# A change to a kernel

A Trainium2 kernel in raw Bass. Each change is traced through the code before it is run; then its result is given, and at the end why.

## The inputs

From the reference program:

~~~python
D_MODEL = 1024
BATCH = 1
SEQ = 256
DEPTH = 2
HEAD_DIM = 64
N_Q_A = 16
N_KV_A = 2
GROUP_A = N_Q_A // N_KV_A
WINDOW = 128
BLOCK = 128
N_H_B = 16
ROT_DIM = HEAD_DIM // 4
ROPE_THETA = 500000.0
D_FF = -(-8 * D_MODEL // (3 * 256)) * 256
N_MIXERS = 2
N_A = (DEPTH + 1) // 2
N_B = DEPTH // 2
QKV_A = (N_Q_A + 2 * N_KV_A) * HEAD_DIM
QKV_B = 3 * N_H_B * HEAD_DIM
EPS = 1e-6
DEPTH_2 = 1
D_MIX = D_MODEL
D_A = D_MIX // 2
D_B = D_MIX - D_A
N_HEADS_A = 8
HEAD_DIM_A = D_A // N_HEADS_A
N_GROUPS_B = 8
GROUP_DIM_B = D_B // N_GROUPS_B
CHUNK = 128
CONV_WIDTH = 31
D_IN = 2 * D_A + 2 * D_B
D_FF_2 = -(-8 * D_MODEL // (3 * 256)) * 256
N_MOD = 6
_drawn_inputs = setup_inputs
def setup_inputs(seed=0):
    out = dict(first_inputs(seed))
    for name, value in second_inputs(seed + 1).items():
        if name != "x":
            out[name + "_2"] = value
    return out
def setup_inputs(seed=0):
    import zlib
    import numpy as np
    out = dict(_drawn_inputs(seed))
    spreads = {}
    factors = {'ada_b': 3.793,
     'norm1_g': 4.121,
     'q_norm_a': 8.0,
     'k_norm_a': 8.0,
     'sinks_a': 6.178,
     'b_in_2': 6.057,
     'a_ln_g_2': 18.811,
     'a_ln_b_2': 43.473,
     'b_conv_b_2': 4.953,
     'b_gn_g_2': 7.866,
     'b_gn_b_2': 40.211,
     'out_norm_a_g_2': 3.547,
     'out_norm_b_g_2': 2.994,
     'a_spatial_b_2': 4.201,
     'norm2_g_2': 4.137,
     'ada_f_b_2': 2.717}
    for name, (base, spread) in spreads.items():
        noise = np.random.default_rng([zlib.crc32(name.encode()), seed]).standard_normal(out[name].shape)
        drawn = base * np.exp(spread * noise) if base else spread * noise
        out[name] = __import__('jax').numpy.asarray(drawn.astype(out[name].dtype))
    for name, factor in factors.items():
        out[name] = (out[name] * factor).astype(out[name].dtype)
    return out
~~~

## The kernel

This version passes the check below. Parts that the changes do not touch are left out, as marked.

~~~python
from contextlib import ExitStack
import numpy as np
import concourse.bass as bass
from concourse import mybir
F32 = mybir.dt.float32
F32R = mybir.dt.float32r
BF16 = mybir.dt.bfloat16
I32 = mybir.dt.int32
ALU = mybir.AluOpType
ACT = mybir.ActivationFunctionType
AX_X = mybir.AxisListType.X
P = 128
D = 1024
T = 256
KT = D // P
# ... lines 16 to 39 left out
U0 = starts(UNITS)
# ... lines 41 to 49 left out
QA_GROUPS = [[0], [1, 2, 3, 4], [5, 6, 7, 8]]
# ... lines 51 to 88 left out
    for base in (0, HD):
# ... lines 90 to 99 left out
    for base in (0, HD):
# ... lines 101 to 122 left out
def build(nc, a, out):
    ctx = ExitStack()
    with ctx:
        def sb(name, shape, dt=F32, stack=ctx):
            return stack.enter_context(nc.sbuf_tensor(name, shape, dt))
        def ps(name, shape):
            return ctx.enter_context(nc.psum_tensor(name, shape, F32))
        def sem(name):
            return ctx.enter_context(nc.semaphore(name))
        RAW = sb("RAW", [P, 4, 2048])
        WH = sb("WH", [P, 4, 2048], F32R)
        WL = sb("WL", [P, 4, 2048], F32R)
        ADA = sb("ADA", [P, 2, 4, 512])
        ACC = sb("ACC", [P, 2, 512])
        X = sb("X", [P, KT, T])
        XH = sb("XH", [P, KT, T], F32R)
        XL = sb("XL", [P, KT, T], F32R)
        TMP = sb("TMP", [P, KT, T])
        CONST = sb("CONST", [P, K_W])
        VC = sb("VC", [P, N_ROWS])
        MOD = sb("MOD", [P, 160])
        COND = sb("COND", [P, 2 * KT])
# ... lines 145 to 150 stand in the diff
        s1 = ExitStack()
        with s1:
            VROWS = sb("VROWS", [P, ROW_TILES, P], F32, s1)
            CROWS = sb("CROWS", [2 * KT, P], F32, s1)
            CTMP = sb("CTMP", [P, T_W], F32, s1)
            POSI = sb("POSI", [P, T], I32, s1)
            ANG = sb("ANG", [P, 4, T], F32, s1)
            COS = sb("COS", [P, T], F32, s1)
            SIN = sb("SIN", [P, T], F32, s1)
# ... lines 160 to 214 left out
        M = ps("M", [P, 8, T])
        AUX = ps("AUX", [P, 8, T])
# ... lines 217 to 223 left out
        def cc(i):
            return CONST[:, K0["cols"] + i:K0["cols"] + i + 1]
        def vc(name, i, n=1):
            return VC[:, COL[name] + i:COL[name] + i + n]
        def mod(layer, chunk, i, n=1):
            at = layer * 48 + chunk * 8 + i
            return MOD[:, at:at + n]
        IDENT, ROTM, BLK, ONES, TNEG, ONEG = (kc(n) for n in ("ident", "rot", "blk", "ones", "tneg", "oneg"))
        XTOK = TMP[:, :, :].rearrange("p (m a) t -> p m (a t)", m=2)
        landed = [sem(f"landed{i}") for i in range(4)]
        h_ready, l_ready, w_used, bank_done = sem("h_ready"), sem("l_ready"), sem("w_used"), sem("bank_done")
# ... lines 235 to 241 stand in the diff
        crows_in, const_in, early_rows_in, late_rows_in, x_in, pos_in, misc_in = (
            sem(n) for n in ("crows_in", "const_in", "early_rows_in", "late_rows_in", "x_in", "pos_in", "misc_in"))
        c_turned, cond_ready, rows_turned, vc_ready, x_turned = (sem(n) for n in ("c_turned", "cond_ready", "rows_turned", "vc_ready", "x_turned"))
        masks_ready, ang_v, ang_s, trig_ready, sink_ready, gain_ready = (
            sem(n) for n in ("masks_ready", "ang_v", "ang_s", "trig_ready", "sink_ready", "gain_ready"))
        qa_sq, qa_gain, qa_ssq, qa_std, qa_rs, qa_spread, qa_n, qa_rot, qa_c, qa_t2, qa_q, ks_t, ks_ready, v_turn, v_turned, va_ready = (
            sem(n) for n in ("qa_sq", "qa_gain", "qa_ssq", "qa_std", "qa_rs", "qa_spread", "qa_n", "qa_rot", "qa_c", "qa_t2", "qa_q", "ks_t", "ks_ready", "v_turn", "v_turned", "va_ready"))
        sa_s, sa_m, sa_mr, sa_nm, sa_d, sa_p, sa_e, sa_t, sa_r, sa_pn, sa_tr, sa_ptc, sa_o = (
            sem(n) for n in ("sa_s", "sa_m", "sa_mr", "sa_nm", "sa_d", "sa_p", "sa_e", "sa_t", "sa_r", "sa_pn", "sa_tr", "sa_ptc", "sa_o"))
        qb_ev, sb_z, sb_zp, sb_az, sb_ex, sb_ln, sb_sp, sb_e, sb_a, sb_o = (
            sem(n) for n in ("qb_ev", "sb_z", "sb_zp", "sb_az", "sb_ex", "sb_ln", "sb_sp", "sb_e", "sb_a", "sb_o"))
        mx_in, mx_tril, mx_wt_t, mx_wt, mx_pad, mx_sg, mx_y0, cv_c, dg_ready, dg_used, cv_ready, ug_ready = (
            sem(n) for n in ("mx_in", "mx_tril", "mx_wt_t", "mx_wt", "mx_pad", "mx_sg", "mx_y0", "cv_c", "dg_ready", "dg_used", "cv_ready", "ug_ready"))
        v_x, v_g, v_mu, v_c, v_s2, v_sd, v_rs, v_n, v_b = (sem(n) for n in ("v_x", "v_g", "v_mu", "v_c", "v_s2", "v_sd", "v_rs", "v_n", "v_b"))
        gn_mu, gn_c, gn_sq, gn_var, gn_std, gn_rs, gn_spread, gn_n, yb_ready = (
            sem(n) for n in ("gn_mu", "gn_c", "gn_sq", "gn_var", "gn_std", "gn_rs", "gn_spread", "gn_n", "yb_ready"))
        sp_done, ya_t, ya_ready = sem("sp_done"), sem("ya_t"), sem("ya_ready")
        on_sq, on_ssq, on_std, on_rs, on_spread, on_t = (sem(n) for n in ("on_sq", "on_ssq", "on_std", "on_rs", "on_spread", "on_t"))
        xo_ready, o_turned, o_copied, o_stored = (sem(n) for n in ("xo_ready", "o_turned", "o_copied", "o_stored"))
# ... lines 261 to 294 left out
        def _(sp):
# ... lines 296 to 298 left out
            def ada_load(src, col, b, i=0, halves=(0, 1)):
                if not isinstance(col, int):
                    col = sp.snap(col)
                for h in halves:
# ... lines 303 to 306 left out
                    sp.dma_start(ADA[:, h, :, :], src[:, 4 * h:4 * h + 4, bass.ds(col, 512)]).then_inc(a_landed[h], 16)
# ... lines 308 to 314 left out
            def load_square(base, k, src, col, half=None):
                unit_free(base, k)
                s, t0 = slot(base, k), 4 * (k % 2 if half is None else half)
                for q in range(2):
                    sp.dma_start(RAW[:, s, 1024 * q:1024 * q + 1024].rearrange("p (t n) -> p t n", t=2),
                                 src[:, t0 + 2 * q:t0 + 2 * q + 2, col:col + 512]).then_inc(landed[s], 16)
            def load_gate_up(layer, base, k, col, i=0):
# ... lines 322 to 324 left out
                sp.dma_start(view[:, :, 0:256], gate_src[layer][:, t0:t0 + 4, bass.ds(col, 256)]).then_inc(landed[s], 16)
                sp.dma_start(view[:, :, 256:512], up_src[layer][:, t0:t0 + 4, bass.ds(col, 256)]).then_inc(landed[s], 16)
# ... lines 327 to 333 left out
            def feed_forward(layer):
                base, (b0, steps) = U0[f"gu{layer}"], GU_BLOCKS[layer]
                def step(i, before, first):
                    b = b0 + before
                    for k in range(4):
                        load_gate_up(layer, base + 4 * before, k, i * 512 + (512 * before + 256 * (k // 2)), i)
                        if k % 2 == 1:
                            col = i * 512 + 512 * (first % 12 + b - first)
# ... lines 342 to 401 left out
                sp.dma_start(out[0, m * P:(m + 1) * P, :], OUT[:, m, :]).then_inc(o_stored, 16)
            sp.wait_ge(o_stored, 32)
        @block.gpsimd
        def _(pool):
            pool.wait_ge(x_in, 16)
            pool.dma_start(CTMP[:, :], a["temp"]).then_inc(misc_in, 16)
# ... lines 408 to 413 stand in the diff
            for e in range(2):
                pool.dma_start(BSB[HD * e:HD * e + HD, :, :],
                               a["a_spatial_b_2"][0].rearrange("(j e) t -> e j t", e=2)[e].partition_broadcast(HD)).then_inc(mx_in, 16)
# ... lines 417 to 422 stand in the diff
            act.dma_start(POSI[:, :], a["positions"][0].partition_broadcast(P)).then_inc(pos_in, 16)
            def high(base, k, i=0):
                s = slot(base, k)
                act.wait_ge(landed[s], landed_by(base, k, i))
                if base + k >= 4:
                    act.wait_ge(w_used, base + k - 3 + 4 * i)
                act.activation(WH[:, s, :], RAW[:, s, :], ACT.Copy).then_inc(h_ready, 1)
            def wait_tile(stage, group, n, last_unit):
                if n < 2:
                    act.wait_ge(bank_done, BD[stage] + group + 1)
                else:
                    act.wait_ge(w_used, last_unit + 1)
            def norm(n, before=None):
                act.preload_act_table(ACT.Sqrt)
                for j in range(KT):
                    act.wait_ge(x_ready, KT * n + j + 1)
                    act.activation(TMP[:, j, :], X[:, j, :], ACT.Square).then_inc(sq_ready, 1)
                act.wait_ge(ssq_ready, n + 1)
                act.activation(STD[:, :], AUX[:, 0, 0:2], ACT.Sqrt, bias=cc(C_EPS)).then_inc(std_ready, 1)
                if before is not None:
                    before()
                for j in range(KT):
                    act.wait_ge(t_ready, KT * n + j + 1)
                    shift = mod(n // 2, 3 * (n % 2), j)
                    if n == 6:
                        act.activation(XO[:, j, :], TMP[:, j, :], ACT.Identity, bias=shift).then_inc(xo_ready, 1)
                    else:
                        act.activation(XH[:, j, :], TMP[:, j, :], ACT.Identity, bias=shift).then_inc(hh_ready, 1)
            def feed_forward(layer):
                base, m0, td = U0[f"gu{layer}"], FT * layer, BD[f"gu{layer}"]
                def gates(i, g):
                    for n in range(2):
                        act.wait_ge(bank_done, i * 2 + td + g + 1)
                        act.activation(TMP[:, 2 * g + n, :], M[:, 4 * g + n, :], ACT.Silu).then_inc(silu_ready, 1)
                def product_highs(i, g):
                    for n in range(2):
                        act.wait_ge(midf_ready, i * 4 + m0 + 2 * g + n + 1)
                        act.activation(MHF[:, bass.ds((i * 4 + 2 * g + n) * T, T)], TMP[:, 4 + 2 * g + n, :], ACT.Copy).then_inc(midh_ready, 1)
# ... lines 461 to 491 left out
            act.activation(COND[:, :], AUX[:, 0, 0:2 * KT], ACT.Silu).then_inc(cond_ready, 1)
# ... lines 493 to 499 left out
            for j in range(KT):
                act.wait_ge(x_turned, j // 2 + 1)
                act.activation(X[:, j, :], M[:, j, :], ACT.Copy).then_inc(x_ready, 1)
# ... lines 503 to 508 left out
            def qa_take(i):
                if i == 0:
                    act.wait_ge(w_used, 1)
# ... lines 512 to 515 left out
                act.activation(QSQ[:, i % 2, :], M[:, QA_PRODUCT[i], :], ACT.Square).then_inc(qa_sq, 1)
# ... lines 517 to 521 left out
                act.activation(rows, M[:, QA_PRODUCT[i], :], ACT.Copy, scale=gain).then_inc(qa_gain, 1)
            def qa_roots(g):
                n = len(QA_GROUPS[g])
                act.wait_ge(qa_ssq, QA_GROUPS[g][-1] + 1)
                act.activation(QSTD[:, g, 0:4 * n], AUX[:, 2 * (g % 2), 0:4 * n], ACT.Sqrt, bias=cc(C_EPS)).then_inc(qa_std, 1)
            act.wait_ge(gain_ready, 1)
            qa_take(0)
            act.activation(VTURN[:, :], M[:, 1, :], ACT.Copy).then_inc(v_turn, 1)
            qa_roots(0)
            act.wait_ge(v_turned, 1)
            act.activation(VA[:, :, :], M[:, 1, :].rearrange("p (m d) -> p m d", m=2), ACT.Copy).then_inc(va_ready, 1)
# ... lines 533 to 536 left out
            act.activation(KS[:, :], AUX[:, 4, :], ACT.Copy).then_inc(ks_ready, 1)
# ... lines 538 to 568 left out
            for b in range(8):
# ... lines 570 to 579 left out
                act.activation(XH[:, b, :], AUX[:, 4, :], ACT.Copy).then_inc(hh_ready, 1)
# ... lines 581 to 584 left out
            def qb_copy(g):
# ... lines 586 to 591 left out
                else:
                    for m in range(2):
                        if m == 0:
                            act.wait_ge(bank_done, BD["qkv_b"] + g + 1)
                        else:
                            act.wait_ge(w_used, base + 2 * g + 2)
# ... lines 598 to 609 left out
            def sb_high(t):
                act.wait_ge(sb_o, 2 * t + 2)
                act.activation((OH if t < 4 else XH)[:, t, :], AUX[:, 0, :], ACT.Copy).then_inc(hh_ready, 1)
# ... lines 613 to 661 left out
            for j in range(4):
                wait_tile("w_in", 0, j, base + 1)
                act.activation(SG[:, j, :], M[:, j, :], ACT.Sigmoid, bias=vc("b_in_2", 12 + j)).then_inc(mx_sg, 1)
# ... lines 665 to 671 left out
            for j in range(4):
                act.wait_ge(gn_c, j + 1)
                act.activation(TMP[:, 4 + j, :], CV[:, j, :], ACT.Square).then_inc(gn_sq, 1)
            act.wait_ge(gn_var, 1)
            act.activation(GSTD[:, :], AUX[:, 5, 0:16], ACT.Sqrt, bias=cc(C_EPS)).then_inc(gn_std, 1)
# ... lines 677 to 691 left out
            for j in range(4):
                act.wait_ge(yb_ready, j + 1)
                act.activation(TMP[:, 4 + j, :], SG[:, j, :], ACT.Square).then_inc(on_sq, 1)
            for j in range(4):
                wait_tile("w_in", 3, j, base + 7)
                act.activation(UG[:, j, :], M[:, 4 + j, :], ACT.Gelu, bias=vc("b_in_2", j)).then_inc(ug_ready, 1)
            def out_norm(turn):
# ... lines 699 to 703 left out
                for j in range(4):
                    act.wait_ge(on_t, 4 * turn + j + 1)
                    act.activation(XH[:, 4 * q + j, :], TMP[:, 4 * q + j, :], ACT.Copy).then_inc(hh_ready, 1)
# ... lines 707 to 709 left out
            for j in range(4):
                act.wait_ge(ya_ready, j + 1)
                act.activation(TMP[:, j, :], UG[:, j, :], ACT.Square).then_inc(on_sq, 1)
# ... lines 713 to 719 left out
        def _(dve):
            GAINS = [("norm1_g", 0), ("norm2_g", 0), ("norm1_g", 8), ("norm2_g", 8), ("norm1_g_2", 0),
                     ("norm2_g_2", 0), ("norm_f_g", 0)]
            def low(base, k, i=0):
                s = slot(base, k)
                dve.wait_ge(h_ready, base + k + 1 + 4 * i)
                dve.tensor_tensor(WL[:, s, :], RAW[:, s, :], WH[:, s, :], ALU.subtract).then_inc(l_ready, 1)
            def ada_sum(b, second, i=0, rows=range(KT)):
                for kt in rows:
                    w = EARLY[b if b < len(EARLY) else 0][:, kt, :]
                    scale = COND[:, KT * second + kt:KT * second + kt + 1]
                    if b < len(EARLY):
                        if kt % 4 == 0:
                            dve.wait_ge(early_landed[b][kt // 4], 16)
                    elif kt % 4 == 0:
                        dve.wait_ge(a_landed[kt // 4], 16 * (b + 1 - len(EARLY)) + 16 * i)
# ... lines 736 to 742 left out
                    else:
                        dve.wait_ge(a_chain, 8 * b + kt + 8 * i)
                        dve.scalar_tensor_tensor(out=acc, in0=w, scalar=scale, in1=acc,
                                                 op0=ALU.mult, op1=ALU.add).then_inc(a_chain, 1)
            def ada_bias(b, i=0):
                dve.wait_ge(acc_red, b + 1 + i)
                at = bass.ds(i * 4 + 4 * b, 4)
                dve.tensor_tensor(MOD[:, at], ADP, VC[:, at], ALU.add).then_inc(mod_ready, 1)
            def wait_tile(stage, group, n, last_unit):
                if n < 2:
                    dve.wait_ge(bank_done, BD[stage] + group + 1)
                else:
                    dve.wait_ge(w_used, last_unit + 1)
            def add_tile(layer, chunk, j, mods):
                if j == 0:
                    dve.wait_ge(mod_ready, mods)
                dve.scalar_tensor_tensor(out=X[:, j, :], in0=M[:, j, :], scalar=mod(layer, chunk, j), in1=X[:, j, :],
                                         op0=ALU.mult, op1=ALU.add).then_inc(x_ready, 1)
            def norm(n):
                dve.wait_ge(mod_ready, MODS_BY_NORM[n])
                if n > 0:
                    dve.wait_ge(t_ready, KT * n)
                if n == 1:
                    dve.wait_ge(vc_ready, ROW_TILES)
                name, at = GAINS[n]
                dve.scalar_tensor_tensor(out=COEF[:, :], in0=mod(n // 2, 3 * (n % 2) + 1, 0, KT), scalar=1.0,
                                         in1=vc(name, at, KT), op0=ALU.add, op1=ALU.mult).then_inc(coef_ready, 1)
                dve.wait_ge(std_ready, n + 1)
                dve.reciprocal(RSTD[:, :], STD[:, :]).then_inc(rstd_ready, 1)
                dve.wait_ge(coef_ready, n + 1)
                dve.wait_ge(rstd_spread, n + 1)
                fill = 3 * (n // 2) + 2 * (n % 2)
                for j in range(KT + 2):
                    if j < KT:
                        dve.scalar_tensor_tensor(out=TMP[:, j, :], in0=X[:, j, :], scalar=COEF[:, j:j + 1], in1=AUX[:, 1, :],
                                                 op0=ALU.mult, op1=ALU.mult).then_inc(t_ready, 1)
                    if j >= 2 and n < 6:
                        q = j - 2
                        dve.wait_ge(hh_ready, KT * fill + q + 1)
                        dve.scalar_tensor_tensor(out=XL[:, q, :], in0=TMP[:, q, :], scalar=mod(n // 2, 3 * (n % 2), q),
                                                 in1=XH[:, q, :], op0=ALU.add, op1=ALU.subtract).then_inc(xin_ready, 1)
# ... lines 784 to 846 left out
            def add_down(layer):
                for j in range(KT):
                    if j < KT - 2:
                        dve.wait_ge(bank_done, BD[f"dn{layer}"] + j // 2 + 1)
                    else:
                        dve.wait_ge(w_used, U0[f"dn{layer}"] + 11)
                    add_tile(layer, 5, j, MODS_BY_DOWN[layer])
            def add_out(stage, layer, g):
                last = U0[stage] + (2 + g if stage == "wo_b" else 2 * g + 1)
                for n in range(4):
                    wait_tile(stage, g, n, last)
# ... lines 858 to 866 left out
            dve.tensor_scalar(A1, A0, float(1 / (2 * np.pi)), ROUND, ALU.mult, ALU.add).then_inc(ang_v, 1)
            dve.wait_ge(ang_v, 3)
            dve.tensor_scalar(A2, A1, -ROUND, None, ALU.add).then_inc(ang_v, 1)
            for q, part in enumerate(two_pi_parts()):
                dve.wait_ge(ang_v, 4 + q)
                src, dst = (A0, A1) if q % 2 == 0 else (A1, A0)
                dve.scalar_tensor_tensor(out=dst, in0=A2, scalar=-part, in1=src, op0=ALU.mult, op1=ALU.add).then_inc(ang_v, 1)
# ... lines 874 to 886 left out
            dve.tensor_scalar(COS[:, :], COS[:, :], cc(C_ROPE), cc(C_KEEP), ALU.mult, ALU.add).then_inc(trig_ready, 1)
# ... lines 888 to 896 left out
            def qa_keys():
                dve.wait_ge(qa_spread, 1)
                dve.tensor_tensor(QN[:, 0, :], QA[:, 8, :], M[:, 2, :], ALU.mult).then_inc(qa_n, 1)
            def qa_rope(i):
# ... lines 901 to 908 left out
                dve.tensor_tensor(QT2[:, i % 2, :], AUX[:, 4, :], SIN[:, :], ALU.mult).then_inc(qa_t2, 1)
            def qa_add(i):
                dve.wait_ge(qa_t2, i + 1)
                dve.tensor_tensor(QA[:, QA_ROWS[i], :], QA[:, QA_ROWS[i], :], QT2[:, i % 2, :], ALU.add).then_inc(qa_q, 1)
# ... lines 913 to 935 left out
            def sa_max(b):
# ... lines 937 to 958 left out
                dve.tensor_tensor(small(2), sink, small(1), ALU.add).then_inc(sa_d, 1)
            def sa_divide(b):
# ... lines 961 to 965 left out
                dve.tensor_tensor(SM[:, p, 4, :], RS_SUM[:, p, :], SM[:, p, 3, :], ALU.add).then_inc(sa_t, 1)
                dve.wait_ge(sa_t, b + 1)
                dve.reciprocal(SM[:, p, 5, :], SM[:, p, 4, :]).then_inc(sa_r, 1)
            def attn_low(fill, b):
                dve.wait_ge(hh_ready, KT * fill + b + 1)
                o = AUX[:, 4, :] if fill == 1 else AUX[:, 0, :]
                high_, low_ = (OH, OL) if fill == 4 and b < 4 else (XH, XL)
                dve.tensor_tensor(low_[:, b, :], o, high_[:, b, :], ALU.subtract).then_inc(xin_ready, 1)
# ... lines 974 to 1000 left out
            def sb_abs(h):
# ... lines 1002 to 1007 left out
                dve.scalar_tensor_tensor(out=AZ[:, h % 3, :], in0=ZP[:, h % 3, :], scalar=-2.0, in1=z,
                                         op0=ALU.mult, op1=ALU.add).then_inc(sb_az, 1)
            def sb_plus(h):
# ... lines 1011 to 1013 left out
                dve.tensor_tensor(SP[:, h % 3, :], ZP[:, h % 3, :], AZ[:, h % 3, :], ALU.add).then_inc(sb_sp, 1)
# ... lines 1015 to 1060 left out
            for j in range(4):
                dve.wait_ge(mx_sg, j + 1)
                wait_tile("w_in", 1, j, base + 3)
                dve.scalar_tensor_tensor(out=Y0[:, j, CONV - 1:], in0=M[:, 4 + j, :], scalar=vc("b_in_2", 8 + j), in1=SG[:, j, :],
                                         op0=ALU.add, op1=ALU.mult).then_inc(mx_y0, 1)
# ... lines 1066 to 1071 left out
            def taps(lo, hi):
                with dve.Fori(lo, hi) as k:
                    for j in range(4):
                        src, w = tap(k, j)
                        dve.wait_ge(cv_c, k * 4 + (j - 3 - 4 * PE_TAPS))
                        dve.scalar_tensor_tensor(out=CV[:, j, :], in0=src, scalar=w, in1=CV[:, j, :],
                                                 op0=ALU.mult, op1=ALU.add).then_inc(cv_c, 1)
            dve.wait_ge(mx_pad, 1)
            dve.wait_ge(mx_y0, 4)
            for j in range(4):
                src, w = tap(PE_TAPS, j)
                dve.tensor_scalar(CV[:, j, :], src, w, vc("b_conv_b_2", j), ALU.mult, ALU.add).then_inc(cv_c, 1)
            taps(PE_TAPS + 1, CONV)
            ada_sum(MIX_BLOCK, 1)
            for j in range(4):
                dve.wait_ge(dg_used, 4 * PE_TAPS - 2 + 2 * (j // 2))
                dve.wait_ge(cv_c, 4 * (CONV - PE_TAPS))
                dve.tensor_tensor(CV[:, j, :], CV[:, j, :], AUX[:, j, :], ALU.add).then_inc(cv_ready, 1)
            for j in range(4):
                dve.wait_ge(gn_mu, j // 2 + 1)
                dve.tensor_tensor(CV[:, j, :], CV[:, j, :], AUX[:, j, :], ALU.subtract).then_inc(gn_c, 1)
            low(U0["w_out"], 0)
            ada_bias(MIX_BLOCK)
            for m in range(2):
                if m == 0:
                    dve.wait_ge(bank_done, BD["w_in"] + 3)
                else:
                    dve.wait_ge(w_used, base + 6)
                dve.tensor_tensor(VX[:, m, :], MB[:, m, :], BV[:, :], ALU.add).then_inc(v_x, 1)
# ... lines 1101 to 1108 left out
            for j in range(4):
                dve.wait_ge(gn_spread, j // 2 + 1)
                dve.tensor_tensor(CV[:, j, :], CV[:, j, :], AUX[:, j, :], ALU.mult).then_inc(gn_n, 1)
# ... lines 1112 to 1118 left out
            for m in range(2):
                dve.wait_ge(v_n, m + 1)
                dve.tensor_tensor(VN[:, m, :], VN[:, m, :], LNB[:, :], ALU.add).then_inc(v_b, 1)
            low(U0["w_out"], 1)
            def out_norm(turn, rows, name):
# ... lines 1124 to 1130 left out
                for j in range(4):
                    dve.wait_ge(hh_ready, KT * 7 + 4 * turn + j + 1)
                    dve.tensor_tensor(XL[:, 4 * q + j, :], TMP[:, 4 * q + j, :], XH[:, 4 * q + j, :], ALU.subtract).then_inc(xin_ready, 1)
            out_norm(0, SG, "out_norm_b_g_2")
            low(U0["w_out"], 2)
            for j in range(4):
                dve.wait_ge(sp_done, j // 2 + 1)
                bias = BSB[:, j, :].unsqueeze(1).to_broadcast([P, 2, P])
                dve.tensor_tensor(TMP[:, j, :].rearrange("p (c t) -> p c t", c=2), AUX[:, j, :].rearrange("p (c t) -> p c t", c=2),
                                  bias, ALU.add).then_inc(ya_t, 1)
            for j in range(4):
                dve.wait_ge(ya_t, j + 1)
                dve.wait_ge(ug_ready, j + 1)
                dve.tensor_tensor(UG[:, j, :], TMP[:, j, :], UG[:, j, :], ALU.mult).then_inc(ya_ready, 1)
            low(U0["w_out"], 3)
            out_norm(1, UG, "out_norm_a_g_2")
            for n in range(4):
                if n < 2:
                    dve.wait_ge(bank_done, BD["w_out"] + 1)
                else:
                    dve.wait_ge(w_used, U0["w_out"] + 3)
# ... lines 1152 to 1154 left out
            norm(6)
        @block.tensor
        def _(pe):
            def three(out_ap, wh, wl, xh, xl, start, stop):
                pe.matmul(out_ap, wh, xh, start=start, stop=False, skip_group_check=True)
                pe.matmul(out_ap, wh, xl, start=False, stop=False, skip_group_check=True)
                return pe.matmul(out_ap, wl, xh, start=False, stop=stop, skip_group_check=True)
            def unit(base, k, i, taus, kts, x_of, first, last, by_rows=None, between=None):
# ... lines 1163 to 1168 stand in the diff
                for at, (q, n) in enumerate(pairs):
                    if by_rows is not None and n == 0:
                        pe.wait_ge(xin_ready, KT * by_rows + kts[q] + 1)
                    tau, col = taus[n]
                    xh, xl = x_of(kts[q])
                    cols = slice(q * width + col, q * width + col + P)
                    ends = last and q == len(kts) - 1
                    mm = three(M[:, tau, :], WH[:, s, cols], WL[:, s, cols], xh, xl,
                               first and q == 0 and tau % 2 == 0, ends)
                    if at == len(pairs) - 1:
                        mm.then_inc(w_used, 1)
                    elif ends and tau % 2 == 1:
                        mm.then_inc(bank_done, 1)
                    if between is not None and q == len(kts) - 1 and n < len(taus) - 1:
                        between[n]()
            def operand(kt):
                return XH[:, kt, :], XL[:, kt, :]
            def group(base, g, st, i=0, fill=None, middle=None, between=None):
                taus = [(4 * st + n, n * P) for n in range(4)]
                unit(base, 2 * g, i, taus, range(0, 4), operand, True, False, fill)
                if fill is not None:
                    pe.wait_ge(xin_ready, KT * fill + KT)
# ... lines 1191 to 1198 stand in the diff
                row = 2048 // len(kts)
                for m in range(2):
                    for q, kt in enumerate(kts):
                        rows = slice(m * P, m * P + P)
                        wh, wl = (w[:, s, q * row + col:q * row + col + width] for w in (WH, WL))
                        start = first and q == 0 and outs[m][1]
                        ends = last and q == len(kts) - 1
                        pe.matmul(outs[m][0], XH[:, kt, rows], wh, start=start, stop=False, skip_group_check=True)
                        pe.matmul(outs[m][0], XL[:, kt, rows], wh, start=False, stop=False, skip_group_check=True)
                        mm = pe.matmul(outs[m][0], XH[:, kt, rows], wl, start=False, stop=ends, skip_group_check=True)
                    if m == 1:
                        mm.then_inc(w_used, 1)
                    elif last and width == 512:
                        mm.then_inc(bank_done, 1)
            def ada_reduce(b, i=0):
                pe.wait_ge(a_chain, 8 * b + 8 + 8 * i)
                if b > 0:
                    pe.wait_ge(mod_ready, b + i)
                for j in range(4):
                    mm = pe.matmul(AUX[:, 6, j:j + 1], ACC[:, acc_slot(b), j * P:(j + 1) * P], cc(C_ONE), start=True, stop=True)
# ... lines 1219 to 1229 stand in the diff
                pe.wait_ge(rstd_ready, n + 1)
                spread(AUX[:, 1, :], RSTD, 0).then_inc(rstd_spread, 1)
            def token_means(sums, squares, columns, first, last):
                n = columns.shape[1]
                for m in range(2):
                    mm = pe.matmul(sums[:, n * m:n * m + n], squares[:, m * P:(m + 1) * P], columns,
                                   start=first and m == 0, stop=last, skip_group_check=True)
                return mm
            def spread(out_ap, columns, at, step=1):
                for m in range(2):
                    col = columns[:, at + step * m:at + step * m + 1]
                    mm = pe.matmul(out_ap[:, m * P:(m + 1) * P], col.to_broadcast([P, out_ap.shape[0]]), IDENT,
                                   start=True, stop=True, skip_group_check=True)
                return mm
# ... lines 1244 to 1250 stand in the diff
                with pe.Fori(1, 5) as i:
                    for g in range(2):
                        pe.wait_ge(midf_ready, i * 4 + m0 + 2 * g - 2)
                        group(base, g, g, i, middle=(lambda: ada_reduce(b0, i)) if g == 1 else None)
                pe.wait_ge(midf_ready, m0 + 18)
                group(base, 10, 0)
                base = U0[f"dn{layer}"]
                def hidden(kt):
                    return MH[:, kt, :], ML[:, kt, :]
# ... lines 1260 to 1266 left out
                down_unit(base, 0, hidden, [4, 5, 6, 7, 0, 1, 2, 3], m0 + 22, True, False)
                down_unit(base, 1, hidden, range(8), None, False, False)
                if 5 in steps:
                    ada_reduce(b0 + 5)
                pe.wait_ge(mid_ready, m0 + 22)
                b0 = DN_BLOCKS[layer]
                with pe.Fori(0, 2) as i:
                    for k in range(2, 6):
                        down_unit(base, k, hidden_at(i, k), range(8), None, False, False, i)
                        if k == 3 and b0 is not None:
# ... lines 1277 to 1286 stand in the diff
                    if set0_free is not None and n == 0:
                        pe.wait_ge(midf_ready, set0_free)
                    for q in range(2):
                        xh, xl = x_of(2 * k + q)
                        cols = slice(q * D + n * P, q * D + n * P + P)
                        mm = three(M[:, n, :], WH[:, s, cols], WL[:, s, cols], xh, xl, first and q == 0 and n % 2 == 0, False)
                    if at == KT - 1:
# ... lines 1294 to 1301 stand in the diff
            def turn_rows(tiles):
                for r in tiles:
                    n = ROWS_IN_TILE[r]
                    mm = pe.transpose(AUX[:, 2 + r // 2, (r % 2) * P:(r % 2) * P + n], VROWS[0:n, r, :], IDENT[0:n, 0:n])
                mm.then_inc(rows_turned, 1)
            pe.wait_ge(early_rows_in, 16 * row_dmas(EARLY_ROWS))
            turn_rows(EARLY_ROWS)
# ... lines 1309 to 1317 left out
            def qa_mean(i):
                g, first = [(g, t[0]) for g, t in enumerate(QA_GROUPS) if i in t][0]
# ... lines 1320 to 1325 left out
                token_means(AUX[:, 2 * (g % 2), at:at + 4], QSQ[:, i % 2, :], BLK[:, 0:P:HD], i == first, True).then_inc(qa_ssq, 1)
# ... lines 1327 to 1331 left out
            def qa_turn(i):
# ... lines 1333 to 1339 left out
                pe.matmul(AUX[:, 4, :], ROTM, QN[:, i % 4, :], start=True, stop=True).then_inc(qa_rot, 1)
            def swap_keys():
                pe.wait_ge(qa_q, 1)
                pe.matmul(AUX[:, 4, :], CTMP[:, T0["swap"]:T0["swap"] + P], QA[:, 8, :], start=True, stop=True).then_inc(ks_t, 1)
            pe.wait_ge(l_ready, base + 1)
            for kt in range(KT):
                pe.wait_ge(xin_ready, kt + 1)
                cols = slice(kt * 256, kt * 256 + P)
                three(M[:, 0, :], WH[:, 0, cols], WL[:, 0, cols], *operand(kt), kt == 0, kt == KT - 1)
                cols = slice(kt * 256 + P, kt * 256 + 2 * P)
                mm = three(M[:, 1, :], WH[:, 0, cols], WL[:, 0, cols], *operand(kt), False, kt == KT - 1)
            mm.then_inc(w_used, 1)
            pe.wait_ge(misc_in, 48)
            sets = [[(4 + n, n * P) for n in range(4)], [(n, n * P) for n in range(4)]]
# ... lines 1354 to 1362 left out
            unit(base, 2, 0, sets[0], range(4, 8), operand, False, True,
                 between=[spread_key_roots, lambda: qa_turn(0), lambda: None])
# ... lines 1365 to 1368 left out
            unit(base, 3, 0, sets[1], range(0, 4), operand, True, False,
                 between=[lambda: None, lambda: [qa_mean(i) for i in range(1, 5)], lambda: qa_turn(1)])
            ada_reduce(5)
            unit(base, 4, 0, sets[1], range(4, 8), operand, False, True,
                 between=[lambda: qa_turn(2), lambda: qa_turn(3), lambda: qa_turn(4)])
# ... lines 1374 to 1382 left out
            def sa_turn(b):
                for e in range(2):
# ... lines 1385 to 1387 left out
                    for blk in range(3):
                        cols = slice(blk * P, blk * P + P)
                        mm = pe.transpose(AB4[:, e, cols], PR[:, b % 2, e, cols], IDENT)
                    mm.then_inc(sa_tr, 1)
            def sa_rows(b):
                kv = slice(HD * (b // 4), HD * (b // 4) + HD)
                if b >= 1:
                    pe.wait_ge(xin_ready, KT + b)
# ... lines 1396 to 1411 left out
            for b in range(8):
                sa_turn(b)
                if b + 2 < 8:
                    sa_scores(b + 2)
                if b % 2 == 0 and b > 0:
                    ada_reduce(5 + b // 2)
# ... lines 1418 to 1424 stand in the diff
                t, rows = h // 2, slice(HD * (h % 2), HD * (h % 2) + HD)
                if h >= 2:
                    pe.wait_ge(sb_a, h - 1)
                bank = AB4[:, 1 + h % 2, :]
                pe.matmul(bank[:, 0:2 * P], KB[rows, t, 0:P], QB[rows, t, :], start=True, stop=False, skip_group_check=True)
                pe.matmul(bank[:, 2 * P:3 * P], KB[rows, t, P:2 * P], QB[rows, t, P:2 * P], start=False, stop=False, skip_group_check=True)
                pe.matmul(bank[:, 0:P], IDB[:, :], MASKB[:, :], start=False, stop=False, skip_group_check=True)
                pe.matmul(bank[:, 2 * P:3 * P], IDB[:, :], MASKB[:, :], start=False, stop=True, skip_group_check=True).then_inc(sb_z, 1)
            def sb_logs(h):
# ... lines 1434 to 1437 left out
                pe.matmul(bank[:, 2 * P:3 * P], TNEG, sp_[:, 2 * P:3 * P], start=False, stop=True, skip_group_check=True).then_inc(sb_e, 1)
            def sb_rows(h):
                t, e = h // 2, h % 2
                if t >= 1 and e == 0:
                    pe.wait_ge(xin_ready, KT * 4 + t)
# ... lines 1443 to 1446 left out
                pe.matmul(o[:, P:2 * P], VB[:, 1, v], AB[:, h % 2, 2 * P:3 * P], start=False, stop=True, skip_group_check=True).then_inc(sb_o, 1)
            def heads(kt):
                return (OH[:, kt, :], OL[:, kt, :]) if kt < 4 else operand(kt)
            def tiles_of(k, st, kts, tile, first, last):
# ... lines 1451 to 1453 left out
                for q, kt in enumerate(kts):
                    xh, xl = operand(kt)
                    cols = slice(q * 512 + tile * P, q * 512 + tile * P + P)
                    mm = three(M[:, 4 * st + tile, :], WH[:, s, cols], WL[:, s, cols], xh, xl,
                               first and q == 0 and tile % 2 == 0, last and q == 3)
                if tile == 3:
                    mm.then_inc(w_used, 1)
                elif last and tile == 1:
                    mm.then_inc(bank_done, 1)
            def rows_of(k, st, q, first):
# ... lines 1464 to 1466 left out
                pe.wait_ge(xin_ready, KT * 4 + q + 1)
                xh, xl = heads(q)
                for n in range(4):
                    cols = slice(q * 512 + n * P, q * 512 + n * P + P)
                    mm = three(M[:, 4 * st + n, :], WH[:, s, cols], WL[:, s, cols], xh, xl,
                               first and q == 0 and n % 2 == 0, False)
                if q == 3:
                    mm.then_inc(w_used, 1)
            def value_rows(k, st, kts, m, half, first, last):
# ... lines 1476 to 1486 left out
                if half == 1 and m == 1:
                    mm.then_inc(w_used, 1)
                elif half == 1 and last:
                    mm.then_inc(bank_done, 1)
            def project(c):
                k, at = 6 + c // 4, c % 4
                lower, kts = k % 2 == 0, range(4 * (k % 2), 4 * (k % 2) + 4)
                if c == 0:
                    pe.wait_ge(qb_ev, 8)
                if c == 8:
                    pe.wait_ge(qb_ev, 10)
                if c == 16:
                    pe.wait_ge(qb_ev, 14)
                if k < 10:
# ... lines 1501 to 1507 stand in the diff
            outs = [(MB[:, m, :], True) for m in range(2)]
            values(base, 4, range(0, 4), 0, 512, outs, True, False)
            pe.wait_ge(qb_ev, 8)
            sb_scores(0)
            values(base, 5, range(4, 8), 0, 512, outs, False, True)
            ada_reduce(21)
# ... lines 1514 to 1539 left out
                if h + 2 < 16:
                    if h == 6:
                        pe.wait_ge(qb_ev, 18)
                    sb_scores(h + 2)
                if h < 8:
                    project(c)
                    c += 1
# ... lines 1547 to 1556 stand in the diff
                mm = pe.transpose(AB4[:, h // 4, (h % 4) * P:(h % 4) * P + P], WSP[:, h, :], IDENT)
            mm.then_inc(mx_wt_t, 1)
            group(base, 1, 1)
            pe.wait_ge(mx_wt, 2)
            pe.wait_ge(mx_pad, 1)
            pe.wait_ge(mx_y0, 4)
            def two_taps(i, k0, first, last):
                for q in range(DIAGS):
# ... lines 1565 to 1567 left out
                    pe.matmul(AUX[:, j, :], WSP[:, q, :], rows, start=first and k == 0 and j % 2 == 0, stop=last and k == 1,
                              skip_group_check=True).then_inc(dg_used, 1)
# ... lines 1570 to 1587 left out
            taus = [(4 + n, n * P) for n in range(4)]
# ... lines 1589 to 1618 left out
                    out_spread(0)
            base = U0["w_out"]
            sets = [[(n, n * P) for n in range(4)], [(4 + n, n * P) for n in range(4)]]
            pe.wait_ge(xin_ready, KT * 7 + 4)
            unit(base, 0, 0, sets[0], range(4, 8), operand, True, False)
            out_norm(1)
            pe.wait_ge(ug_ready, 4)
# ... lines 1626 to 1634 stand in the diff
                        pe.wait_ge(xo_ready, j + 1)
                    mm = pe.transpose(M[:, 4 * m + j // 2, (j % 2) * P:(j % 2) * P + P], XO[:, j, m * P:(m + 1) * P], IDENT)
                    if j % 4 == 3:
                        mm.then_inc(o_turned, 1)
_INS = ["x", "c", "positions", "ada_w", "ada_b", "norm1_g", "norm2_g", "wqkv_a", "q_norm_a", "k_norm_a",
        "sinks_a", "wo_a", "wqkv_b", "wo_b", "w_gate", "w_up", "w_down", "c_2", "ada_w_2", "ada_b_2",
        "norm1_g_2", "w_in_2", "b_in_2", "a_ln_g_2", "a_ln_b_2", "a_spatial_w_2", "a_spatial_b_2",
# ... lines 1642 to 1658 left out
~~~

## The check

Each version is built for the chip and then run in the instruction-level simulator with its race detector on. The run must end, and the outputs must be finite and agree with the reference within bounds. A version can fail by a data race, a semaphore race, a deadlock, NaN or inf, wrong values, a read of memory that it has not written, or a refusal by the build. The simulator fills memory that was never written with NaN and refuses most reads of bytes that still belong to an earlier tile.

## Change 1, to the kernel above

~~~diff
--- before.py
+++ after.py
@@ -145,6 +145,7 @@
         COEF = sb("COEF", [P, KT])
         STD = sb("STD", [P, 2])
         RSTD = sb("RSTD", [P, 2])
+        SQS = sb("SQS", [P, T])
         IDB = sb("IDB", [P, P], BF16)
         MASKA = sb("MASKA", [P, 3 * P], BF16)
         MASKB = sb("MASKB", [P, P], BF16)
@@ -235,7 +236,7 @@
         a_landed = [sem(f"a_landed{i}") for i in range(2)]
         early_landed = [[sem(f"early_landed{i}_{h}") for h in range(2)] for i in range(len(EARLY))]
         a_chain, acc_red, mod_ready = sem("a_chain"), sem("acc_red"), sem("mod_ready")
-        x_ready, sq_ready, ssq_ready, std_ready = sem("x_ready"), sem("sq_ready"), sem("ssq_ready"), sem("std_ready")
+        x_ready, sq_ready, sq_sum, ssq_ready, std_ready = (sem(n) for n in ("x_ready", "sq_ready", "sq_sum", "ssq_ready", "std_ready"))
         rstd_ready, rstd_spread, coef_ready, t_ready = (sem(n) for n in ("rstd_ready", "rstd_spread", "coef_ready", "t_ready"))
         hh_ready, xin_ready = sem("hh_ready"), sem("xin_ready")
         silu_ready, midf_ready, midh_ready, mid_ready = (sem(n) for n in ("silu_ready", "midf_ready", "midh_ready", "mid_ready"))
@@ -408,6 +409,17 @@
             for h in range(2):
                 pool.dma_start(SINK[:, h, :], a["sinks_a"][0].partition_broadcast(P)).then_inc(misc_in, 16)
             load_rows(pool, LATE_ROWS, late_rows_in)
+            def square_sum(n):
+                if n >= 1:
+                    pool.wait_ge(ssq_ready, n)
+                pool.wait_ge(sq_ready, KT * n + 2)
+                pool.tensor_tensor(SQS[:, :], TMP[:, 0, :], TMP[:, 1, :], ALU.add).then_inc(sq_sum, 1)
+                for j in range(2, 4):
+                    pool.wait_ge(sq_ready, KT * n + j + 1)
+                    pool.wait_ge(sq_sum, 3 * n + j - 1)
+                    pool.tensor_tensor(SQS[:, :], SQS[:, :], TMP[:, j, :], ALU.add).then_inc(sq_sum, 1)
+            for n in range(4):
+                square_sum(n)
             pool.wait_ge(w_used, U0["w_in"])
             pool.dma_start(WSP[:, :, :], a["a_spatial_w_2"][0].rearrange("h t s -> t h s")).then_inc(mx_in, 16)
             pool.dma_start(TRIL[:, :], a["tril"]).then_inc(mx_in, 16)
@@ -417,6 +429,8 @@
             pool.dma_start(LNG[:, :], a["a_ln_g_2"][0].partition_broadcast(P)).then_inc(mx_in, 16)
             pool.dma_start(LNB[:, :], a["a_ln_b_2"][0].partition_broadcast(P)).then_inc(mx_in, 16)
             pool.dma_start(BV[:, :], a["b_in_2"][0, DA:2 * DA].partition_broadcast(P)).then_inc(mx_in, 16)
+            for n in range(4, 7):
+                square_sum(n)
         @block.scalar
         def _(act):
             act.dma_start(CONST[:, :], a["kept"]).then_inc(const_in, 16)
@@ -1163,6 +1177,21 @@
                 s = slot(base, k)
                 pe.wait_ge(l_ready, base + k + 1 + 4 * i)
                 width = 2048 // len(kts)
+                if by_rows is not None and not last:
+                    for q, kt in enumerate(kts):
+                        xh, xl = x_of(kt)
+                        pe.wait_ge(hh_ready, KT * by_rows + kt + 1)
+                        for n, (tau, col) in enumerate(taus):
+                            cols = slice(q * width + col, q * width + col + P)
+                            pe.matmul(M[:, tau, :], WH[:, s, cols], xh, start=first and q == 0 and tau % 2 == 0, stop=False,
+                                      skip_group_check=True)
+                            pe.matmul(M[:, tau, :], WL[:, s, cols], xh, start=False, stop=False, skip_group_check=True)
+                        pe.wait_ge(xin_ready, KT * by_rows + kt + 1)
+                        for n, (tau, col) in enumerate(taus):
+                            cols = slice(q * width + col, q * width + col + P)
+                            mm = pe.matmul(M[:, tau, :], WH[:, s, cols], xl, start=False, stop=False, skip_group_check=True)
+                    mm.then_inc(w_used, 1)
+                    return
                 pairs = [(q, n) for n in range(len(taus)) for q in range(len(kts))]
                 if by_rows is not None:
                     pairs = [(q, n) for q in range(len(kts)) for n in range(len(taus))]
@@ -1191,8 +1220,6 @@
                 if middle is not None:
                     middle()
                 unit(base, 2 * g + 1, i, taus, range(4, 8), operand, False, True, between=between)
-            def early_means(n):
-                return [lambda: mean_square(n, 0), lambda: [mean_square(n, 1), mean_square(n, 2)], lambda: mean_square(n, 3)]
             def values(base, k, kts, col, width, outs, first, last):
                 s = slot(base, k)
                 pe.wait_ge(l_ready, base + k + 1)
@@ -1219,11 +1246,15 @@
                 mm.then_inc(acc_red, 1)
             def mean_square(n, j):
                 pe.wait_ge(sq_ready, KT * n + j + 1)
-                mm = token_means(AUX[:, 0, 0:2], TMP[:, j, :], ONES[:, 0:1], j == 0, j == KT - 1)
+                mm = token_means(AUX[:, 0, 0:2], TMP[:, j, :], ONES[:, 0:1], j == 4, j == KT - 1)
                 if j == KT - 1:
                     mm.then_inc(ssq_ready, 1)
-            def norm(n, done=0, blocks=()):
-                for j in range(done, KT):
+            def norm(n, blocks=()):
+                for j in range(4, 6):
+                    mean_square(n, j)
+                pe.wait_ge(sq_sum, 3 * n + 3)
+                token_means(AUX[:, 0, 0:2], SQS, ONES[:, 0:1], False, False)
+                for j in range(6, KT):
                     mean_square(n, j)
                 for b in blocks:
                     ada_reduce(b)
@@ -1244,7 +1275,7 @@
             def feed_forward(layer):
                 base, m0 = U0[f"gu{layer}"], FT * layer
                 b0, steps = GU_BLOCKS[layer]
-                norm(2 * layer + 1, 4)
+                norm(2 * layer + 1)
                 group(base, 0, 0, 0, 3 * layer + 2)
                 group(base, 1, 1)
                 ada_reduce(b0)
@@ -1277,10 +1308,8 @@
                             ada_reduce(b0, i * 2)
                         if k == 5 and b0 is not None:
                             ada_reduce(b0 + 1, i * 2)
-                n = 2 * layer + 2
-                down_unit(base, 10, hidden, range(8), None, False, True,
-                          between={4: [0], 5: [1], 6: [2, 3]}, norm_at=n)
-            def down_unit(base, k, x_of, order, set0_free, first, ending, i=0, between=None, norm_at=None):
+                down_unit(base, 10, hidden, range(8), None, False, True)
+            def down_unit(base, k, x_of, order, set0_free, first, ending, i=0):
                 s = slot(base, k)
                 pe.wait_ge(l_ready, base + k + 1 + 4 * i)
                 for at, n in enumerate(order):
@@ -1294,8 +1323,6 @@
                         mm.then_inc(w_used, 1)
                     elif ending and n % 2 == 1:
                         mm.then_inc(bank_done, 1)
-                    for j in (between or {}).get(n, []):
-                        mean_square(norm_at, j)
             pe.wait_ge(const_in, 16)
             pe.wait_ge(crows_in, 32)
             pe.transpose(AUX[:, 0, 0:2 * KT], CROWS[:, :], IDENT[0:2 * KT, 0:2 * KT]).then_inc(c_turned, 1)
@@ -1418,7 +1445,7 @@
                 sa_rows(b)
             ada_reduce(9)
             group(U0["wo_a"], 0, 0, 0, 1)
-            group(U0["wo_a"], 1, 1, middle=lambda: ada_reduce(10), between=early_means(1))
+            group(U0["wo_a"], 1, 1, middle=lambda: ada_reduce(10))
             feed_forward(0)
             base = U0["qkv_b"]
             def sb_scores(h):
@@ -1501,7 +1528,7 @@
                     tiles_of(k, 1 if k < 8 else 0, kts, at, lower, not lower)
                 else:
                     value_rows(k, 1, kts, at // 2, at % 2, lower, not lower)
-            norm(2, 4)
+            norm(2)
             group(base, 0, 0, 0, 3)
             group(base, 1, 1)
             pe.wait_ge(qb_ev, 4)
@@ -1547,10 +1574,10 @@
             sb_rows(15)
             last_rows = [[(4 * st + n, n * P) for n in range(4)] for st in range(2)]
             unit(U0["wo_b"], 2, 0, last_rows[0], range(4, 8), heads, False, True, by_rows=4)
-            unit(U0["wo_b"], 3, 0, last_rows[1], range(4, 8), heads, False, True, between=early_means(3))
+            unit(U0["wo_b"], 3, 0, last_rows[1], range(4, 8), heads, False, True)
             feed_forward(1)
             base = U0["w_in"]
-            norm(4, 4)
+            norm(4)
             group(base, 0, 0, 0, 6)
             pe.wait_ge(mx_tril, 1)
             for h in range(8):
@@ -1626,9 +1653,9 @@
             unit(base, 1, 0, sets[1], range(4, 8), operand, True, False, between=[lambda: out_spread(1), lambda: None, lambda: None])
             pe.wait_ge(xin_ready, KT * 8)
             unit(base, 2, 0, sets[0], range(0, 4), operand, False, True)
-            unit(base, 3, 0, sets[1], range(0, 4), operand, False, True, between=early_means(5))
+            unit(base, 3, 0, sets[1], range(0, 4), operand, False, True)
             feed_forward(2)
-            norm(6, 4)
+            norm(6)
             for m in range(2):
                 for j in range(KT):
                     if m == 0:
~~~

### Trace

1. Hunks in order.
   - `SQS`, a new [P, T] F32 SBUF tensor (1 KiB per partition).
   - A new semaphore `sq_sum`.
   - Pool: `square_sum(n)`, called for n = 0..3 before the `w_used` wait and for n = 4..6 after the late DMAs; it touches SQS, TMP[0..3], `sq_ready`, `ssq_ready`, `sq_sum`.
   - `unit`: a new branch for `by_rows is not None and not last`, which reads XH after `hh_ready` and XL after `xin_ready`, and writes the M banks.
   - `early_means` removed.
   - `mean_square` starts at j == 4; `norm` loses `done` and adds the SQS product.
   - `feed_forward`, `down_unit` and the calls that used `between=early_means(...)` or `norm(n, 4)` are adapted.

2. SQS and `sq_sum`. SQS is allocated from `ctx`, before `s1` opens, so it does not share bytes with the staged tensors. The growth is 1 KiB and the total cannot be formed, since many allocations are left out. semaphore joins a list that stays below the 256 on the core, of which some are reserved.

3. Legality of the Pool adds. `pool.tensor_tensor(SQS[:, :], TMP[:, 0, :], TMP[:, 1, :], ALU.add)` has three F32 [128, 256] operands, all in SBUF. The Trainium skill bars GpSimd from PSUM, which these adds do not touch. TMP is F32, and the argument order matches the DVE calls.

4. Counts of `sq_sum`, by hand.
   - n = 0: wait `sq_ready` 2, add 0+1, value 1. j = 2: wait `sq_ready` 3 and `sq_sum` 0+2-1 = 1, value 2. j = 3: wait `sq_ready` 4 and `sq_sum` 2, value 3. PE waits 3.
   - n = 3: wait `ssq_ready` 3 and `sq_ready` 26; inner waits 10 and 11; PE waits 12.
   - n = 6: wait `ssq_ready` 6 and `sq_ready` 50; inner waits 19 and 20; PE waits 21 = 7·3.
   The in-place chain waits on its own semaphore at each link, so relaxed Pool ordering does not matter. The counts close.

5. Can Pool overwrite SQS while PE still reads it? The first add of n waits `ssq_ready >= n`. That increment sits on the j = 7 matmul of norm n-1, issued after the SQS matmuls, and the Trainium skill states that matmuls complete in program order. Closed.

6. Can TMP[0..3] be overwritten while Pool reads? The next writer is DVE's `out=TMP[:, j, :]` in norm, behind `rstd_spread >= n+1`. That comes from PE's spread, which waits `rstd_ready`, then `std_ready`, then `ssq_ready`, and PE issues the last mean only after `sq_sum >= 3n+3`. ACT's writes of TMP after the norm follow `t_ready`, hence the same chain. Pool's reads are therefore ordered ahead of every later writer. On the read side, `sq_ready` KT·n+j+1 is the count that PE already uses for tile j.

7. Does Pool's place in the program deadlock? Before `square_sum(0)` come only the `x_in` wait, DMAs and `load_rows`, whose body is left out but which existed before. Norms 0 to 3 all precede stage w_in, so the adds end before `w_used` reaches U0["w_in"]. That value comes with the last unit of down layer 1, which needs norm 3 but not norm 4. Pool then issues its DMAs without waiting on them and adds for n = 4, which PE wants in `norm(4)`. `mx_in` is wanted only after that. Norm 5 and 6 need nothing further from Pool than its adds for n = 5 and 6. No cycle appears.

8. The PSUM group in `norm`. PE order is j = 4, 5, SQS, 6, 7. j = 4, m = 0 has start=True and clears the bits of AUX bank 0; m = 1 finds its column clear and overwrites. SQS comes with `first=False`, `last=False` and accumulates into both columns; j = 7 stops. Each of the 8 tiles is counted once: 4+5+(0+1+2+3)+6+7. The sum in fp32 only changes rounding. AUX[:, 1, :] shares this bank and DVE reads it during a norm, but `mean_square(n, 4)` waits `sq_ready` 8n+5, and those squares follow x updates that DVE issues after the earlier norm and that need results of that norm. Means now start later than before, so no earlier collision is created.

9. New branch of `unit`: who reaches it? `group(..., fill)` passes `first=True, last=False, by_rows=fill` with kts 0..3: fills 1, 2, 3, 5, 6, 8. The wo_b unit with `by_rows=4` has `last=True` and keeps the old path. `between` is None for a group's first unit, so the early `return` drops nothing in the printed calls.

10. Accumulation in the branch. q = 0: tau 0 WH·xh with start clears bank 0 of M, WL·xh adds; tau 1 finds bits clear, overwrites, then adds; tau 2 starts the next bank; tau 3 likewise. Then xl products add to all four. q = 1..3 only add. The start condition never falls on a tile whose bank already holds wanted sums, because both starts (tau 0, 2) precede their odd partner. The products are those of `three`: wh·xh, wh·xl, wl·xh. `ends` was always False here, so no `bank_done` is lost. The last matmul (q = 3, n = 3) carries one `w_used`, after every read of the slot.

11. Is `hh_ready` the right count? DVE waits `hh_ready, KT * fill + q + 1` before reading the same XH[q], with fill = 3*(n//2)+2*(n%2): n = 1 gives 2, n = 2 gives 3, n = 3 gives 5, n = 4 gives 6, n = 5 gives 8. These match the fills of `feed_forward` (3·layer+2), qkv_b and w_in. For wo_a, fill 1, `attn_low` uses the same expression, and `sa_rows(7)` has already waited `xin_ready` 15. XL is read only after `xin_ready`.

12. PE now enters M earlier than `xin_ready` allowed. Could DVE or ACT still read M? For a norm fill, the first `hh_ready` follows `t_ready` of that norm, which follows `ssq_ready`, hence all eight squares and all eight `x_ready`. Those increments are on the very instructions that read M (`add_tile`). So M is drained before PE writes, and no bank collision arises. For fill 1 the timing does not move, by step 11.

13. Removed early means took waits on `sq_ready` 8n+1..4 inside units. `norm` waits 8n+5 onward, which is larger, and in every printed place it follows directly or as the first action of `feed_forward`. All six early-mean users of `between` (norms 1, 3, 5 and the three downs) are gone. `down_unit` calls still fit: `hidden_at(...), range(8), None, False, False, i` lands on `i`. The call of norm 0 is left out, so its arguments against the new signature cannot be checked; the printed lines show no conflict.

14. Weighing. The riskiest access is PE's write of M after `hh_ready` alone, closed by the `x_ready` increments on the M readers ahead of `ssq_ready`. The next is Pool's reuse of SQS, closed by `pool.wait_ge(ssq_ready, n)`. No race, cycle or lost product was found; the forecast is a pass, with slight doubt for the left-out norm 0 call and the SBUF total.

Verdict before the run: it passes the check (chance of passing: 88 in 100).

### Result

The version passed the check. It also gave the right result on a Trainium2 chip.

## Why change 1 passed

A near version deadlocked:

~~~text
DeadlockException: Deadlock detected!
simulate(): machine quiescent with 56 timeline(s) still parked — deadlock:
  core 0 I-10448: parked on SemWait { wait: SyncWait { sync_type: semaphore, id: 118, ant_name: Some("a_chain"), wait_mode: sem_ge_reg, wait_value: None, wait_reg: Some("SP_tmp_448") }, receive_overhead_ns: 0 }
  core 0 I-1748: parked on SemWait { wait: SyncWait { sync_type: semaphore, id: 121, ant_name: Some("x_ready"), wait_mode: sem_ge_imm, wait_value: Some(29), wait_reg: None }, receive_overhead_ns: 8 }
[cut]
~~~

From that version to this one:

~~~diff
--- before.py
+++ after.py
@@ -1178,5 +1178,5 @@
                 pe.wait_ge(l_ready, base + k + 1 + 4 * i)
                 width = 2048 // len(kts)
-                if by_rows is not None:
+                if by_rows is not None and not last:
                     for q, kt in enumerate(kts):
                         xh, xl = x_of(kt)
@@ -1194,5 +1194,9 @@
                     return
                 pairs = [(q, n) for n in range(len(taus)) for q in range(len(kts))]
+                if by_rows is not None:
+                    pairs = [(q, n) for q in range(len(kts)) for n in range(len(taus))]
                 for at, (q, n) in enumerate(pairs):
+                    if by_rows is not None and n == 0:
+                        pe.wait_ge(xin_ready, KT * by_rows + kts[q] + 1)
                     tau, col = taus[n]
                     xh, xl = x_of(kts[q])
~~~

The easiest break is the lost `bank_done`. The new branch ends with `mm.then_inc(w_used, 1)` and `return`, so it never reaches `elif ends and tau % 2 == 1:` and `mm.then_inc(bank_done, 1)`. The guard `if by_rows is not None and not last:` keeps the one printed unit with both `by_rows` and `last` out of it: the `wo_b` unit with `heads, False, True, by_rows=4`. The group units that do enter have `last` False, so they owe no `bank_done`.

The near version tested only `by_rows is not None`, so that unit signalled `w_used` but not `bank_done` for tau 1. In `add_out` the wait of g = 0, `BD[stage] + group + 1`, is then likely met late by the increment of the next unit. The wait of g = 1 is one short for ever. Tiles 0 to 3 bring `x_ready` to 24 + 4 = 28. The message shows an instruction parked on 29, which fits ACT's square of j = 4 in norm 3. The `a_chain` wait likely follows from DVE being parked; the printed part of the message does not show the `bank_done` wait itself.

The rule comes from the code: a path that returns early must make every increment that its callers' consumers count. The added `pairs` lines give the excluded unit its row order and `xin_ready` waits.

The trace in hindsight. The forecast was right. Steps 9 and 10 decided it: the `wo_b` unit keeps the old path, and "`ends` was always False here, so no `bank_done` is lost". Step 14 ranks the early write of M and the reuse of SQS above this, though the near version broke at the lost increment.

The `sq_sum` counts (3, 12, 21), the fills and the `hh_ready` targets recount correctly.

The pass settles for this program the doubts on the unprinted call of norm 0, the SBUF total and the SQS and M accesses; the chip gave the right result too. Step 7 rested on the left-out order of `UNITS`, step 13 on the unseen norm 0 call, and step 12 partly on left-out lines of the adds into X.

To carry over. When a new branch in a shared matmul helper returns early, list every semaphore increment on the old path and check, for each caller's flags, that the branch makes it or excludes that caller. A missed count may be met by a later increment, so the hang can show one group further on.
